# A change to a kernel

A Trainium2 kernel in raw Bass. Each change is traced through the code before it is run; then its result is given, and at the end why.

## The inputs

From the reference program:

~~~python
D_MODEL = 1024
BATCH = 1
SEQ = 256
DEPTH = 2
N_EVEN = (DEPTH + 1) // 2
N_ODD = DEPTH // 2
SB_HEADS = 8
SB_HEAD_DIM = 64
SB_WIDTH = SB_HEADS * SB_HEAD_DIM
Q_BLOCK = 128
CONV_WIDTH = D_MODEL // 2
CONV_KERNEL = 31
EVEN_IN = 3 * SB_WIDTH + 2 * CONV_WIDTH
EVEN_MIX = SB_WIDTH + CONV_WIDTH
POOL_WINDOWS = (2, 4, 8, 16)
POOL_GROUP = D_MODEL // len(POOL_WINDOWS)
N_EXPERTS = 64
TOP_K = 8
N_GROUPS = 8
TOPK_GROUPS = 4
EXPERT_FF = 256
SHARED_FF = 256
ROUTED_SCALE = 2.5
MOE_BLOCK = 256
EPS = 1e-6
kernel_name = "hybrid_sb_conformer_pool_moe_adaln"
_drawn_inputs = setup_inputs
def setup_inputs(seed: int = 0) -> dict:
    key = jax.random.key(seed)
    ks = jax.random.split(key, 26)
    f32 = jnp.float32
    D = D_MODEL
    nrm = lambda k, shape, fan: jax.random.normal(k, shape, f32) * (fan ** -0.5)
    rnd = lambda k, shape, s: s * jax.random.normal(k, shape, f32)
    return {
        "x": jax.random.normal(ks[0], (BATCH, SEQ, D), f32),
        "c": jax.random.normal(ks[1], (BATCH, D), f32),
        "ada_w": rnd(ks[2], (DEPTH, D, 6 * D), 0.01),
        "ada_b": rnd(ks[3], (DEPTH, 6 * D), 0.02),
        "norm1_g": 1.0 + rnd(ks[4], (DEPTH, D), 0.05),
        "norm2_g": 1.0 + rnd(ks[5], (DEPTH, D), 0.05),
        "ev_w_in": nrm(ks[6], (N_EVEN, D, EVEN_IN), D),
        "ev_dw_w": nrm(ks[7], (N_EVEN, CONV_KERNEL, 1, CONV_WIDTH), CONV_KERNEL),
        "ev_dw_b": rnd(ks[8], (N_EVEN, CONV_WIDTH), 0.02),
        "ev_ln_g": 1.0 + rnd(ks[9], (N_EVEN, CONV_WIDTH), 0.05),
        "ev_ln_b": rnd(ks[10], (N_EVEN, CONV_WIDTH), 0.02),
        "ev_w_out": nrm(ks[11], (N_EVEN, EVEN_MIX, D), EVEN_MIX),
        "od_w_in": nrm(ks[12], (N_ODD, D, D), D),
        "od_w_grp": nrm(ks[13], (N_ODD, len(POOL_WINDOWS), POOL_GROUP, POOL_GROUP), POOL_GROUP),
        "od_scale": 1.0 + rnd(ks[14], (N_ODD, D), 0.1),
        "od_w_out": nrm(ks[15], (N_ODD, D, D), D),
        "moe_w_router": nrm(ks[16], (DEPTH, D, N_EXPERTS), D),
        "moe_bias": rnd(ks[17], (DEPTH, N_EXPERTS), 0.01),
        "moe_w1": nrm(ks[18], (DEPTH, N_EXPERTS, D, EXPERT_FF), D),
        "moe_w3": nrm(ks[19], (DEPTH, N_EXPERTS, D, EXPERT_FF), D),
        "moe_w2": nrm(ks[20], (DEPTH, N_EXPERTS, EXPERT_FF, D), EXPERT_FF),
        "sh_w1": nrm(ks[21], (DEPTH, D, SHARED_FF), D),
        "sh_w3": nrm(ks[22], (DEPTH, D, SHARED_FF), D),
        "sh_w2": nrm(ks[23], (DEPTH, SHARED_FF, D), SHARED_FF),
        "final_g": 1.0 + rnd(ks[24], (D,), 0.05),
    }
def setup_inputs(seed=0):
    import zlib
    import numpy as np
    out = dict(_drawn_inputs(seed))
    spreads = {}
    factors = {'norm1_g': 2.785, 'ev_dw_b': 5.718, 'ev_ln_g': 4.267, 'ev_ln_b': 19.397}
    for name, (base, spread) in spreads.items():
        noise = np.random.default_rng([zlib.crc32(name.encode()), seed]).standard_normal(out[name].shape)
        drawn = base * np.exp(spread * noise) if base else spread * noise
        out[name] = __import__('jax').numpy.asarray(drawn.astype(out[name].dtype))
    for name, factor in factors.items():
        out[name] = (out[name] * factor).astype(out[name].dtype)
    return out
~~~

## The kernel

This version passes the check below. Parts that the changes do not touch are left out, as marked.

~~~python
from contextlib import ExitStack
import concourse.bass as bass
from concourse import mybir
F32 = mybir.dt.float32
F32R = mybir.dt.float32r
I32 = mybir.dt.int32
ALU = mybir.AluOpType
ACT = mybir.ActivationFunctionType
AX_X = mybir.AxisListType.X
P = 128
D = 1024
T = 256
TC = T // P
KD = D // P
HEADS, DH = 8, 64
# ... lines 16 to 21 left out
PADP = 16
E = 64
GROUPS, PER = 8, 8
TOPG = 4
FF = 256
# ... lines 27 to 29 left out
BLK = 64
NBLK = T // BLK
PAIRS = E // 2
ADA = 6 * D
UNIT = 2048
NSLOT = 12
UC = UNIT // KD
ADAC = ADA // PAIRS
HB = 256
TW = P + 4
LOG0 = 23
LIST = 64
V_C, V_G1, V_G2, V_OS, V_DW, V_DB, V_LG, V_LB, V_N = 0, 8, 24, 40, 48, 172, 176, 180, 184
class Chain:
    def __init__(self, eng, sem):
        self.eng, self.sem, self.n = eng, sem, 0
    def step(self, ins):
        ins.then_inc(self.sem, 1)
        self.n += 1
        return self.n
    def wait(self, upto=None):
        self.eng.wait_ge(self.sem, self.n if upto is None else upto)
def trunk(nc, x_d, vec_d, ada_w, ada_b, ev_w_in, ev_w_out, od_w_in, od_w_grp, od_w_out,
          w_router, moe_bias, w1, w3, w2, s1, s3, s2, final_g, out_d):
    with ExitStack() as ctx:
        def sb(name, shape, dt=F32, where=ctx):
            return where.enter_context(nc.sbuf_tensor(name, shape, dt))
        def sem(name):
            return ctx.enter_context(nc.semaphore(name))
        PS = ctx.enter_context(nc.psum_tensor("PS", [P, 8, 512], F32))
        ring = sb("ring", [P, NSLOT, UNIT])
        x = sb("x", [P, TC, D])
        xn = sb("xn", [P, TC, D])
# ... lines 63 to 69 left out
        scl = sb("scl", [P, 2, KD])
        shf = sb("shf", [P, 2, KD])
# ... lines 72 to 75 left out
        before = sb("before", [P, P])
        ones = sb("ones", [P, P])
        slotno = sb("slotno", [P, E])
        idcol = sb("idcol", [P, 2, 4])
# ... lines 80 to 96 left out
        up = sb("up", [P, KD, PADP + T], where=mixer)
# ... lines 98 to 102 left out
        xh = sb("xh", [P, TC, KD, P], F32R)
        xl = sb("xl", [P, TC, KD, P], F32R)
# ... lines 105 to 107 left out
        xg = xn[:].rearrange("p b (k s) -> p b k s", s=P)
        hot = sb("hot", [P, 2, TC, P], F32R)
        idw = sb("idw", [P, 2, TC, TW], F32R)
        hotT = sb("hotT", [P, TC, TW], F32R)
        wslot = sb("wslot", [P, 1])
        hid = sb("hid", [P, FF])
        hidT = sb("hidT", [P, 2, P])
        yh = sb("yh", [P, D], F32R)
        yl = sb("yl", [P, D], F32R)
# ... lines 117 to 123 left out
        wsp = sb("wsp", [P, TC, 2, E], F32R)
# ... lines 125 to 132 left out
        where = sb("where", [P, TC, 1 + NBLK * E])
        need = sb("need", [P, 8])
        rank = sb("rank", [P, 4])
        pick = sb("pick", [P, 3, LIST])
        ctlf = sb("ctlf", [P, 2 * LIST + 1])
        ctl = sb("ctl", [P, 2 * LIST + 1], I32)
# ... lines 139 to 147 left out
        dve_step = sem("dve_step")
# ... lines 149 to 202 left out
        list_filled = sem("list_filled")
# ... lines 204 to 208 left out
        class Flow:
            def __init__(self, tag):
                self.base = 0
                self.hot_ready = sem(f"{tag}_hot_ready")
                self.gather_filled = sem(f"{tag}_gather_filled")
                self.gather_taken = sem(f"{tag}_gather_taken")
                self.turn_filled = sem(f"{tag}_turn_filled")
                self.turn_taken = sem(f"{tag}_turn_taken")
                self.up_filled = sem(f"{tag}_up_filled")
                self.silu_ready = sem(f"{tag}_silu_ready")
                self.hidden_ready = sem(f"{tag}_hidden_ready")
                self.hidT_filled = sem(f"{tag}_hidT_filled")
                self.hidT_taken = sem(f"{tag}_hidT_taken")
                self.down_filled = sem(f"{tag}_down_filled")
                self.y_high = sem(f"{tag}_y_high")
                self.y_split = sem(f"{tag}_y_split")
# ... lines 225 to 234 stand in the diff
        ADA_FOLDS = [0, 2, 4, 6] + list(range(8, 16))
        ADA_ROWS = [1, 3, 5, 7] + list(range(16, 24))
        even_in = [("in", 0, i) for i in (8, 9, 6, 7, 4, 5, 2, 3, 0, 1)]
        even_units = ([("ada", 0, i) for i in range(8)]
                      + [unit for i in range(8) for unit in (even_in[i], ("ada", 0, 8 + i))] + even_in[8:]
# ... lines 240 to 244 left out
        occupant = [None] * NSLOT
# ... lines 246 to 260 left out
        for l, units in enumerate((even_units, odd_units)):
            rows, ins_seen = [], 0
            for n, unit in enumerate(units):
                s = (first_slot[l] + n) % NSLOT
                uses[s] += 1
                rows.append((unit, s, 16 * uses[s], occupant[s]))
                at[unit] = (s, 16 * uses[s])
                occupant[s] = last_use(unit, ins_seen)
                ins_seen += unit[0] == "in"
            schedule.append(rows)
            expert_uses.append(list(uses))
            before_experts = list(occupant)
# ... lines 273 to 279 stand in the diff
                return ada_w[l].rearrange("(p k) n -> p k n", k=KD)[:, :, i * UC:(i + 1) * UC]
            if kind == "in":
                w = ev_w_in if l == 0 else od_w_in
                return w.rearrange("(p k) n -> p k n", k=KD)[:, :, i * UC:(i + 1) * UC]
# ... lines 284 to 289 left out
        def slot_view(s, rows):
            return ring[:, s, :].rearrange("p (k n) -> p k n", k=rows)
        def piece_bank(i):
            return PS[:, (0, 1, 5, 6)[i % 4], 0:T]
        block = ctx.enter_context(nc.Block())
        @block.sync
        def _(sp):
            sp.dma_start(x[:], x_d.rearrange("(c p) d -> p c d", p=P)).then_inc(x_landed, 16)
# ... lines 298 to 304 stand in the diff
            def load_pair(l, par, it=None, prev=None):
                f = main[l]
                for hf, i in PAIR_ORDER:
                    s = 6 * par + 3 * hf + i
                    if it is None:
                        wait_occupant(prev[s])
                        e = 2 * par + hf
                    else:
                        e = it * 4 + (2 * par + hf)
                        sp.wait_ge(f.up_filled if i < 2 else f.down_filled, it * 2 + (par - 1))
                    sp.dma_start(ring[:, s, :],
                                 (w1, w3, w2)[i][l, bass.ds(e, 1)].rearrange("o (p k) n -> p (o k n)", p=P)
                                 ).then_inc(landed[s], 16)
            def load_ada_next(pair, par, first):
                if not first:
                    sp.wait_ge(adab_used, pair - 1)
                sp.dma_start(adab[par].rearrange("p (k n) -> p k n", k=KD),
                             ada_w[1].rearrange("(p k) n -> p k n", k=KD)[:, :, bass.ds(pair * ADAC, ADAC)]
                             ).then_inc(adab_landed[par], 16)
            for l in range(2):
                rows = schedule[l]
                for unit, s, _, who in rows[:-1]:
                    wait_occupant(who)
                    dst = ring[:, s, :] if unit[0] == "shared" else slot_view(s, 2 if unit[0] == "out" else KD)
                    sp.dma_start(dst, unit_source(unit)).then_inc(landed[s], 16)
                prev = rows[-1]
                for par in range(2):
                    load_pair(l, par, prev=prev)
                if l == 0:
                    sp.wait_ge(split_ready, 1)
                    sp.wait_ge(shared_filled, 1)
                    for j in range(2):
                        load_ada_next(j, j, True)
                with sp.Fori(1, PAIRS // 2) as it:
                    for par in range(2):
# ... lines 340 to 356 stand in the diff
            made = [0]
            def const(ins):
                ins.then_inc(pool_const, 1)
                made[0] += 1
                pool.wait_ge(pool_const, made[0])
            def put(dst, cmp, base, pattern, mult, fill=0.0):
                const(nc.gpsimd.affine_select(out=dst, in_=dst, compare_op=cmp, fill=fill, base=base,
                                              pattern=pattern, channel_multiplier=mult))
# ... lines 365 to 371 left out
            put(before[:], ALU.is_gt, 0, [[1, P]], -1)
            const(nc.gpsimd.memset(ones[:], 1.0))
            const(nc.gpsimd.memset(mean_w[:], 1.0 / CW))
            const(nc.gpsimd.memset(mask[:], 1.0))
            put(mask[:, 0:P], ALU.is_gt, 0, [[1, P]], -1)
            put(mask[:, 2 * P:3 * P], ALU.is_gt, 0, [[1, P]], -1)
            const(nc.gpsimd.memset(negmask[:], -1.0))
            put(negmask[:, 0:P], ALU.is_gt, 0, [[1, P]], -1)
            put(negmask[:, 2 * P:3 * P], ALU.is_gt, 0, [[1, P]], -1)
            const(nc.gpsimd.memset(u[:, :, 0:PADC], 0.0))
            const(nc.gpsimd.iota(slotno[:], pattern=[[1, E]], base=0, channel_multiplier=0,
                                allow_small_or_imprecise_dtypes=True))
            const(nc.gpsimd.iota(idcol[:, 0, :], pattern=[[0, 4]], base=0, channel_multiplier=1,
                                allow_small_or_imprecise_dtypes=True))
            const(nc.gpsimd.iota(idcol[:, 1, :], pattern=[[E, 4]], base=1 + E, channel_multiplier=1,
# ... lines 387 to 407 left out
        def _(act):
# ... lines 409 to 417 left out
            def square_sums(n):
# ... lines 419 to 424 left out
                own.wait()
                nc.scalar.activation(stat[:, 2:4], stat[:, 0:2], ACT.Sqrt, bias=eps[:, 0:1]).then_inc(rms_ready, 1)
            def modulate(n):
# ... lines 428 to 431 left out
                for k in range(KD):
                    act.wait_ge(xT_filled, KD * n + 2 * (k // 2) + 2)
                    nc.scalar.activation(hT[:, k, :], PS[:, k // 2, (k % 2) * HB:(k % 2) * HB + HB], ACT.Identity,
                                         scale=scl[:, n % 2, k:k + 1], bias=shf[:, n % 2, k:k + 1]
# ... lines 436 to 442 left out
            nc.scalar.activation(cond[:], vec[:, V_C:V_C + KD], ACT.Silu).then_inc(cond_ready, 1)
# ... lines 444 to 459 left out
            for b in range(2):
# ... lines 461 to 467 left out
                own.wait()
                own.step(nc.scalar.activation(lg[:], lg[:], ACT.Exp, scale=-1.0))
                own.wait()
                nc.scalar.activation(lg[:], lg[:], ACT.Ln, bias=1.0).then_inc(softplus_ready, 1)
# ... lines 472 to 481 left out
            nc.scalar.activation(PS[:, 6, HB:2 * HB], PS[:, 6, 0:T], ACT.Sqrt, bias=eps[:, 0:1]).then_inc(ln_root, 1)
            act.wait_ge(ln_ready, 1)
            for m in range(MC):
                nc.scalar.activation(mixT[:, 4 + m, :], sig[:, m, :], ACT.Silu, scale=vec[:, V_LG + m:V_LG + m + 1],
                                     bias=vec[:, V_LB + m:V_LB + m + 1]).then_inc(conv_mix, 1)
            def gather_out(f, pr, par, j):
                act.wait_ge(f.gather_filled, (pr + f.base) * 2 + (j + 1))
                for k in range(4 * j, 4 * j + 4):
# ... lines 490 to 507 stand in the diff
                act.wait_ge(logits_filled, l + 1)
                nc.scalar.activation(sc[:], PS[:, 6, 0:TC * E].rearrange("p (c e) -> p c e", c=TC), ACT.Sigmoid
                                     ).then_inc(scores_ready, 1)
                act.wait_ge(shared_filled, l + 1)
                nc.scalar.activation(shs, PS[:, 4, :], ACT.Silu).then_inc(shared_silu, 1)
# ... lines 513 to 542 stand in the diff
            act.wait_ge(xn_ready, 4)
            square_sums(2)
            modulate(2)
            for i in range(KD):
                act.wait_ge(proj_filled, len(PIECES) + i + 1)
                if i == 0:
                    act.wait_ge(pool_consts, 1)
                nc.scalar.copy(up[:, i, PADP:], piece_bank(i)).then_inc(proj_taken, 1)
            for i in range(KD):
                act.wait_ge(grp_filled, i + 1)
                nc.scalar.activation(mixT[:, i, :], piece_bank(i), ACT.Copy, scale=vec[:, V_OS + i:V_OS + i + 1]
# ... lines 554 to 563 left out
        def _(dve):
            own = Chain(dve, dve_step)
            V = nc.vector
            def scale_x(n):
                dve.wait_ge(rms_ready, n + 1)
                own.step(V.reciprocal(stat[:, 0:2], stat[:, 2:4]))
                own.wait()
# ... lines 571 to 574 left out
            def split_x(l):
                for c in range(TC):
                    src = x[:, c, :].rearrange("p (q k) -> p k q", k=KD)
                    own.step(V.tensor_scalar(xh[:, c, :, :], src, stat[:, c:c + 1], None, ALU.mult))
                    own.wait()
# ... lines 580 to 582 left out
            def fold_ada(i):
# ... lines 584 to 588 left out
                part = PS[:, 4, (done % 2) * HB:(done % 2) * HB + UC]
                if done >= 2:
                    dve.wait_ge(ada_used, done - 1)
                for k in range(KD):
                    if k:
                        own.wait()
# ... lines 595 to 612 left out
            def residual(l, which):
# ... lines 614 to 621 left out
                for c in range(TC):
                    for h in range(2):
                        cols = slice(h * 512, (h + 1) * 512)
                        own.wait(own.n if (c, h) == (1, 1) else own.n - 3 + 2 * c + h)
                        ins = V.tensor_tensor(x[:, c, cols], x[:, c, cols], xn[:, c, cols], ALU.add)
                ins.then_inc(xn_ready, 1)
            def route(l):
                dve.wait_ge(scores_ready, l + 1)
                own.step(V.tensor_tensor(bz[:], sc[:], biasr[:, l:l + 1, :].to_broadcast([P, TC, E]), ALU.add))
                own.wait()
# ... lines 632 to 635 left out
                own.wait()
                own.step(V.tensor_tensor(gsc[:], top[:, :, 0], top[:, :, 1], ALU.add))
                own.wait()
                for c in range(TC):
# ... lines 640 to 644 left out
                    own.wait()
                    own.step(V.tensor_tensor(geq[:, cs, :], geq[:, cs, :], lower[:], ALU.mult))
                own.wait()
                own.step(V.tensor_tensor(gcmp[:], gcmp[:], geq[:], ALU.add))
                own.wait()
                own.step(V.tensor_reduce(grank[:], gcmp[:], AX_X, ALU.add))
                own.wait()
                own.step(V.tensor_scalar(grank[:], grank[:], TOPG - 0.5, None, ALU.is_lt))
                own.wait()
                own.step(V.tensor_scalar(goff[:], grank[:], BIG, -BIG, ALU.mult, ALU.add))
                own.wait()
# ... lines 656 to 658 left out
                own.wait()
                own.step(V.tensor_tensor(bz_g, bz_g, goff[:].unsqueeze(2).to_broadcast(by_group), ALU.add))
                own.wait()
                for c in range(TC):
                    own.step(V.max(t8[:, c, :], bz[:, c, :]))
                own.wait()
                for c in range(TC):
                    own.step(V.match_replace(bz2[:, c, :], t8[:, c, :], bz[:, c, :], -3e38))
                own.wait()
# ... lines 668 to 676 left out
                own.wait()
                own.step(V.tensor_reduce(wsum[:], wts[:], AX_X, ALU.add))
                own.wait()
                own.step(V.reciprocal(wsum[:], wsum[:]))
                own.wait()
# ... lines 682 to 684 left out
                own.wait()
                own.step(V.tensor_copy(wsp[:, :, 0, :], wts[:]))
                own.wait()
                own.step(V.tensor_tensor(wsp[:, :, 1, :], wts[:], wsp[:, :, 0, :].bitcast(F32), ALU.subtract))
                dve.wait_ge(pos_filled, l + 1)
                w0 = where[:, :, 1:1 + E]
                own.step(V.scalar_tensor_tensor(out=w0, in0=PS[:, 6, HB:HB + TC * E].rearrange("p (c e) -> p c e", c=TC),
                                                scalar=1.0, in1=sel[:], op0=ALU.add, op1=ALU.mult))
                own.step(V.memset(where[:, :, 0:1], -1.0))
                own.wait()
                own.step(V.tensor_scalar(w0, w0, -1.0, None, ALU.add))
                own.wait()
            def block_list(l):
                own.step(V.tensor_copy(need[0:E, 6:7], PS[0:E, 6, HB + P:HB + P + 1]))
                for b in range(1, NBLK):
                    own.step(V.tensor_scalar(where[:, :, 1 + b * E:1 + (b + 1) * E], where[:, :, 1:1 + E],
                                             -float(BLK * b), None, ALU.add))
                own.wait()
                own.step(V.tensor_scalar(need[0:E, 0:3], blkno[0:E, 0:3], need[0:E, 6:7], None, ALU.is_lt))
                own.step(V.memset(need[0:E, 3:4], 0.0))
                own.wait()
                own.step(V.tensor_copy(need[0:E, 4:5], need[0:E, 0:1]))
                V.tensor_tensor(need[0:E, 5:6], need[0:E, 0:1], need[0:E, 1:2], ALU.add).then_inc(need_ready, 1)
                dve.wait_ge(rank_filled, l + 1)
                own.step(V.scalar_tensor_tensor(out=rank[0:E, 0:3], in0=PS[0:E, 4, 0:3], scalar=1.0,
                                                in1=need[0:E, 0:3], op0=ALU.add, op1=ALU.mult))
                own.wait()
                own.step(V.tensor_scalar(rank[0:E, 0:3], rank[0:E, 0:3], -1.0, None, ALU.add))
                own.wait()
                for b in range(3):
# ... lines 715 to 721 stand in the diff
            def one_hot(f, pr, par, wait_turn):
                if wait_turn:
                    dve.wait_ge(f.turn_filled, pr + (f.base - 1))
                for c in range(TC):
                    for hf in range(2):
                        V.tensor_scalar(hot[:, par, c, hf * BLK:(hf + 1) * BLK], slotno[:],
                                        where[:, c, bass.ds(pr * 2 + (1 + hf), 1)], None, ALU.is_equal)
                for c in range(TC):
                    ins = V.tensor_copy(idw[:, par, c, P:TW].rearrange("p (s e) -> p s e", s=2),
# ... lines 731 to 763 stand in the diff
                wv = adab[par].rearrange("p (k n) -> p k n", k=KD)
                cols = acc[:, bass.ds(pr * ADAC, ADAC)]
                for k in range(KD):
                    if k:
                        dve.wait_ge(ada_step, pr * (KD - 1) + k)
                    ins = V.scalar_tensor_tensor(out=cols if k == KD - 1 else adat[:], in0=wv[:, k, :],
                                                 scalar=cond[:, k:k + 1], in1=cols if k == 0 else adat[:],
                                                 op0=ALU.mult, op1=ALU.add)
                    ins.then_inc(ada_step if k < KD - 1 else adab_used, 1)
            def moe(l):
                f = main[l]
                scale_x(2 * l + 1)
                route(l)
                one_hot(f, 0, 0, False)
                one_hot(f, 1, 1, False)
                dve.wait_ge(shared_silu, l + 1)
# ... lines 780 to 811 stand in the diff
            fold_ada(0)
            scale_x(0)
            fold_ada(2)
            fold_ada(4)
# ... lines 816 to 823 left out
            for m in range(MC):
                dve.wait_ge(proj_taken, m + 1)
                dve.wait_ge(proj_filled, 4 + m + 1)
                V.tensor_tensor(u[:, m, PADC:], piece_bank(4 + m), sig[:, m, :], ALU.mult).then_inc(conv_in, 1)
            dve.wait_ge(conv_in, MC)
            def conv_tap(j):
                for m in range(MC):
                    y = PS[:, 2 + m // 2, (m % 2) * HB:(m % 2) * HB + HB]
                    tap = vec[:, V_DW + m * TAPS + j:V_DW + m * TAPS + j + 1]
                    if j == 0:
                        own.step(V.tensor_scalar(y, u[:, m, 0:T], tap, vec[:, V_DB + m:V_DB + m + 1], ALU.mult, ALU.add))
                    else:
                        own.wait(taps_at[m])
                        ins = V.scalar_tensor_tensor(out=y, in0=u[:, m, j:j + T], scalar=tap, in1=y,
                                                     op0=ALU.mult, op1=ALU.add)
# ... lines 839 to 844 left out
            def log_gates(b):
                dve.wait_ge(softplus_ready, b + 1)
                own.step(V.scalar_tensor_tensor(out=lg[:], in0=zs[:], scalar=0.0, in1=lg[:], op0=ALU.max, op1=ALU.add))
                own.wait()
                V.tensor_tensor(lg[:], lg[:], negmask[:].unsqueeze(1).to_broadcast([P, 4, 384]), ALU.mult
                                ).then_inc(logm_ready, 1)
            def exponents(b):
                for hh in range(4):
                    h = 4 * b + hh
                    dve.wait_ge(suffix_filled, h + 1)
                    V.tensor_tensor(zs[:, hh, :], zs[:, hh, :], PS[:, h % 2, 0:384], ALU.add).then_inc(suffix_taken, 1)
            def probabilities(b):
                dve.wait_ge(exp_ready, b + 1)
                V.scalar_tensor_tensor(out=zs[:], in0=zs[:], scalar=1.0,
                                       in1=mask[:].unsqueeze(1).to_broadcast([P, 4, 384]),
                                       op0=ALU.min, op1=ALU.mult).then_inc(probs_ready, 1)
# ... lines 861 to 885 left out
            own.wait()
# ... lines 887 to 896 left out
            for m in range(KD):
# ... lines 898 to 900 left out
                for n in range(g + 1):
                    lo = 1 if n == 0 else 2 ** (n + 1)
                    own.step(V.tensor_tensor(win[:, n, lo:], src[:, lo:], src[:, lo - step:PADP + T - step], ALU.add))
                    own.wait()
# ... lines 905 to 909 left out
                own.wait()
# ... lines 911 to 917 left out
            for c in range(TC):
                own.step(V.tensor_scalar(xn[:, c, :], x[:, c, :], stat[:, c:c + 1], None, ALU.mult))
                own.wait()
                V.tensor_tensor(x[:, c, :], xn[:, c, :], acc[:, 0:D], ALU.mult).then_inc(xn_ready, 1)
        @block.tensor
        def _(pe):
            M = nc.tensor.matmul
# ... lines 925 to 982 left out
            def gather(f, par, j, bank_free):
                if bank_free:
                    pe.wait_ge(*bank_free)
                for k in range(4 * j, 4 * j + 4):
                    o, n = (k % 4) * P, 0
                    for c in range(TC):
                        for part in (xh, xl):
                            ins = M(PS[:, 7, o:o + P], part[:, c, k, :], hot[:, par, c, :],
                                    start=(n == 0), stop=(n == 3))
                            n += 1
                ins.then_inc(f.gather_filled, 1)
            def up(f, par, experts, freed=()):
                for slots in experts:
                    for _, sm, val in slots[0:2]:
                        pe.wait_ge(sm, val)
                for k in range(KD):
                    for hf, slots in enumerate(experts):
                        rows = slice(hf * BLK, (hf + 1) * BLK)
                        s = slots[0][0]
                        w13 = ring[:, s:s + 2, :].rearrange("p j (k n) -> p j k n", k=KD)
                        ins = M(PS[rows, 6, :], xg[:, par, k, rows], w13[:, :, k, :], start=(k == 0), stop=(k == KD - 1))
                        if k == 0 and hf < len(freed):
                            ins.then_inc(freed[hf], 1)
                ins.then_inc(f.up_filled, 1)
            def turn_hidden(f, hidden_at):
                pe.wait_ge(f.hidden_ready, hidden_at)
                for m in range(2):
                    ins = nc.tensor.transpose(PS[:, 6, m * P:(m + 1) * P], hid[:, m::2], ident[:])
                ins.then_inc(f.hidT_filled, 1)
            def turn(f, par, gather_at, freed=None):
                pe.wait_ge(f.gather_taken, gather_at)
                for c in range(TC):
                    ins = M(PS[:, 7, c * HB:c * HB + TW], hot[:, par, c, :], idw[:, par, c, :],
                            start=True, stop=True)
                    if freed is not None and c == 0:
                        ins.then_inc(freed, 1)
                ins.then_inc(f.turn_filled, 1)
            def down(f, experts, hidden_at):
                pe.wait_ge(f.hidT_taken, hidden_at)
                for slots in experts:
                    pe.wait_ge(slots[2][1], slots[2][2])
                for h in range(2):
                    for j in range(2):
                        for hf, slots in enumerate(experts):
                            rows = slice(hf * BLK, (hf + 1) * BLK)
                            ins = M(PS[rows, 4 + h, :], hidT[:, j, rows],
# ... lines 1029 to 1045 stand in the diff
                pe.wait_ge(hT_ready, KD * (n + 1))
                if l == 0:
                    pe.wait_ge(small_landed, 16 * 4)
                else:
                    pe.wait_ge(router_landed, 16)
                for c in range(TC):
                    for k in range(KD):
                        ins = M(PS[:, 6, c * E:(c + 1) * E], hT[:, k, c * P:(c + 1) * P], wr[:, k, :],
                                start=(k == 0), stop=(k == KD - 1))
                ins.then_inc(logits_filled, 1)
                for j in range(2):
                    s = landed_wait(("shared", l, j))
                    wv = slot_view(s, KD)
                    for m in range(2):
                        for k in range(KD):
                            ins = M(PS[:, 4 + j, m * HB:(m + 1) * HB], wv[:, k, m::2], hT[:, k, :],
# ... lines 1062 to 1067 left out
                for c in range(TC):
                    o = PS[:, 6, HB + c * E:HB + (c + 1) * E]
                    if c:
                        M(o, ones[:], sel[:, 0, :], start=True, stop=False)
                    M(o, before[:], sel[:, c, :], start=(c == 0), stop=True)
                for c in range(TC):
                    ins = M(PS[0:E, 6, HB + P:HB + P + 1], sel[:, c, :], ones[:, 0:1],
                            start=(c == 0), stop=(c == TC - 1))
                ins.then_inc(pos_filled, 1)
                f = main[l]
                B = f.base
                pe.wait_ge(f.hot_ready, B + 1)
                pe.wait_ge(split_ready, l + 1)
                for j in range(2):
                    gather(f, 0, j, (f.gather_taken, 2 * B + 1) if j else None)
# ... lines 1083 to 1085 left out
                for c in range(TC):
                    for h in range(2):
                        for j in range(2):
                            ins = M(PS[:, 2 * c + h, :], shid[:, j, c * P:(c + 1) * P],
                                    wv[:, j, h * 512:(h + 1) * 512], start=(j == 0), stop=(j == 1))
                ins.then_inc(shared_used, 1)
                pe.wait_ge(need_ready, l + 1)
                M(PS[0:E, 4, 0:3], before[0:E, 0:E], need[0:E, 0:3], start=True, stop=False)
                M(PS[0:E, 4, 0:3], ones[0:E, 0:E], need[0:E, 3:6], start=False, stop=True).then_inc(rank_filled, 1)
# ... lines 1095 to 1103 stand in the diff
                        return s, landed[s], (pr - par) * 8 + (16 * expert_uses[l][s] + 16)
                    q = pr + B
# ... lines 1106 to 1125 stand in the diff
                    for par in range(2):
# ... lines 1127 to 1155 stand in the diff
                    wv = slot_view(s, KD)
                    for k in range(KD):
                        ins = M(PS[0:1, bank, h * HB:h * HB + UC], cond[:, k:k + 1], wv[:, k, :],
                                start=(k == 0), stop=(k == KD - 1))
                    ins.then_inc(ada_row_filled, 1)
# ... lines 1161 to 1182 left out
            for b in range(2):
                for h in range(4 * b, 4 * b + 4):
                    if h >= 2:
                        pe.wait_ge(z_taken, h - 1)
                    rows = slice(DH * (h % 2), DH * (h % 2) + DH)
# ... lines 1188 to 1196 left out
                for h in range(4 * b, 4 * b + 4):
# ... lines 1198 to 1203 left out
                    M(o[:, T:T + P], suffix[:], lg[:, hh, T:T + P], start=True, stop=True).then_inc(suffix_filled, 1)
# ... lines 1205 to 1234 left out
            pe.wait_ge(adab_used, PAIRS)
# ... lines 1236 to 1286 left out
~~~

## The check

Each version is built for the chip and then run in the instruction-level simulator with its race detector on. The run must end, and the outputs must be finite and agree with the reference within bounds. A version can fail by a data race, a semaphore race, a deadlock, NaN or inf, wrong values, a read of memory that it has not written, or a refusal by the build. The simulator fills memory that was never written with NaN and refuses most reads of bytes that still belong to an earlier tile.

## Change 1, to the kernel above

~~~diff
--- before.py
+++ after.py
@@ -225,10 +225,9 @@
                 self.slotw_ready = sem(f"{tag}_slotw_ready")
                 self.scattered = sem(f"{tag}_scattered")
         main = [Flow(f"main{l}") for l in range(2)]
-        more = [Flow(f"more{l}") for l in range(2)]
         more_up_free = [sem(f"more{l}_up_free") for l in range(2)]
         more_down_free = [sem(f"more{l}_down_free") for l in range(2)]
-        more_landed = [[sem(f"more{l}_landed{s}") for s in range(3)] for l in range(2)]
+        more_landed = [[sem(f"more{l}_landed{s}") for s in range(6)] for l in range(2)]
         PIECES = ([("gate", m) for m in range(4)] + [("val", m) for m in range(4)]
                   + [("v", i) for i in range(4)] + [("k", m) for m in range(4)] + [("q", m) for m in range(4)])
         NACT_EVEN = 16
@@ -273,7 +272,7 @@
             rows.append(before_experts)
             for s in range(NSLOT):
                 uses[s] += PAIRS // 2
-                occupant[s] = "more" if s < 3 else (main[l].down_filled, PAIRS - 1 if s < 6 else PAIRS)
+                occupant[s] = "more" if s < 6 else (main[l].down_filled, PAIRS)
         def unit_source(unit):
             kind, l, i = unit
             if kind == "ada":
@@ -298,7 +297,7 @@
             last_trips = []
             def wait_occupant(who):
                 if who == "more":
-                    sp.wait_ge(more[0].down_filled, last_trips[0])
+                    sp.wait_ge(main[0].down_filled, last_trips[0] + PAIRS)
                 elif who is not None:
                     sp.wait_ge(*who)
             PAIR_ORDER = ((0, 0), (0, 1), (1, 0), (1, 1), (0, 2), (1, 2))
@@ -340,17 +339,18 @@
                         load_pair(l, par, it)
                         if l == 0:
                             load_ada_next(it * 2 + par, par, False)
-                f = main[l]
                 sp.wait_ge(ctl_ready, l + 1)
-                trips = sp.value_load(ctl[0:1, 0:1], min_val=1, max_val=LIST)
+                trips = sp.value_load(ctl[0:1, 0:1], min_val=1, max_val=LIST // 4)
                 last_trips.append(trips)
                 with sp.Fori(0, trips) as i:
-                    e = sp.value_load(ctl[0:1, bass.ds(i + (1 + LIST), 1)], min_val=0, max_val=E - 1)
-                    for n, w in enumerate((w1, w3, w2)):
-                        if n != 1:
-                            sp.wait_ge((more_up_free if n == 0 else more_down_free)[l], i + 1)
-                        sp.dma_start(ring[:, n, :], w[l, bass.ds(e, 1)].rearrange("o (p k) n -> p (o k n)", p=P)
-                                     ).then_inc(more_landed[l][n], 16)
+                    both = [sp.value_load(ctl[0:1, bass.ds(i * 2 + (1 + LIST + hf), 1)], min_val=0, max_val=E - 1)
+                            for hf in range(2)]
+                    for hf, n in PAIR_ORDER:
+                        s = 3 * hf + n
+                        sp.wait_ge((more_down_free if n == 2 else more_up_free)[l], i + 1)
+                        sp.dma_start(ring[:, s, :],
+                                     (w1, w3, w2)[n][l, bass.ds(both[hf], 1)].rearrange("o (p k) n -> p (o k n)", p=P)
+                                     ).then_inc(more_landed[l][s], 16)
             sp.wait_ge(stored, 16 * TC)
         @block.gpsimd
         def _(pool):
@@ -490,18 +490,24 @@
                     ins = nc.scalar.activation(xg[:, par, k, :], PS[:, 7, (k % 4) * P:(k % 4 + 1) * P],
                                                ACT.Identity, scale=scl[:, 1, k:k + 1], bias=shf[:, 1, k:k + 1])
                 ins.then_inc(f.gather_taken, 1)
-            def silu(f, pr, rows=P):
+            def more_gather_out(f, filled, j):
+                act.wait_ge(f.gather_filled, filled)
+                for k in range(4 * j, 4 * j + 4):
+                    ins = nc.scalar.activation(xg[:, 0, k, :], PS[:, 7, (k % 4) * P:(k % 4 + 1) * P],
+                                               ACT.Identity, scale=scl[:, 1, k:k + 1], bias=shf[:, 1, k:k + 1])
+                ins.then_inc(f.gather_taken, 1)
+            def silu(f, pr):
                 act.wait_ge(f.up_filled, pr + (f.base + 1))
-                nc.scalar.activation(hid[0:rows, :], PS[0:rows, 6, 0:FF], ACT.Silu).then_inc(f.silu_ready, 1)
+                nc.scalar.activation(hid[:], PS[:, 6, 0:FF], ACT.Silu).then_inc(f.silu_ready, 1)
             def turn_out(f, pr):
                 act.wait_ge(f.turn_filled, pr + (f.base + 1))
                 nc.scalar.copy(hotT[:], PS[:, 7, :].rearrange("p (c n) -> p c n", c=TC)[:, :, 0:TW]
                                ).then_inc(f.turn_taken, 1)
-            def y_high(f, pr, rows=P):
+            def y_high(f, pr):
                 act.wait_ge(f.down_filled, pr + (f.base + 1))
                 act.wait_ge(f.slotw_ready, pr + (f.base + 1))
-                nc.scalar.activation(yh[0:rows, :].rearrange("p (b n) -> p b n", b=2), PS[0:rows, 4:6, :], ACT.Copy,
-                                     scale=wslot[0:rows, 0:1]).then_inc(f.y_high, 1)
+                nc.scalar.activation(yh[:].rearrange("p (b n) -> p b n", b=2), PS[:, 4:6, :], ACT.Copy,
+                                     scale=wslot[:, 0:1]).then_inc(f.y_high, 1)
             def moe(l):
                 square_sums(2 * l + 1)
                 modulate(2 * l + 1)
@@ -513,30 +519,23 @@
                 f = main[l]
                 for j in range(2):
                     gather_out(f, 0, 0, j)
-                def pair(pr, par, last=False):
+                def pair(pr, par):
                     silu(f, pr)
-                    if not last:
-                        for j in range(2):
-                            gather_out(f, pr + 1, 1 - par, j)
+                    for j in range(2):
+                        gather_out(f, pr + 1, 1 - par, j)
                     turn_out(f, pr)
                     y_high(f, pr)
-                with act.Fori(0, PAIRS // 2 - 1) as it:
+                with act.Fori(0, PAIRS // 2) as it:
                     for par in range(2):
                         pair(it * 2 + par, par)
-                pair(PAIRS - 2, 0)
-                pair(PAIRS - 1, 1, last=True)
-                g = more[l]
                 act.wait_ge(ctl_ready, l + 1)
-                trips = act.value_load(ctl[0:1, 0:1], min_val=1, max_val=LIST)
+                trips = act.value_load(ctl[0:1, 0:1], min_val=1, max_val=LIST // 4)
                 with act.Fori(0, trips) as i:
-                    act.wait_ge(g.gather_filled, i + 1)
-                    for k in range(KD):
-                        ins = nc.scalar.activation(xg[:, 0, k, 0:BLK], PS[:, 7, k * BLK:(k + 1) * BLK], ACT.Identity,
-                                                   scale=scl[:, 1, k:k + 1], bias=shf[:, 1, k:k + 1])
-                    ins.then_inc(g.gather_taken, 1)
-                    silu(g, i, BLK)
-                    turn_out(g, i)
-                    y_high(g, i, BLK)
+                    silu(f, i + PAIRS)
+                    turn_out(f, i + PAIRS)
+                    y_high(f, i + PAIRS)
+                    for j in range(2):
+                        more_gather_out(f, i * 2 + (2 * PAIRS + 3 + j), j)
             copy_gates(0)
             act.wait_ge(xn_ready, 2)
             moe(0)
@@ -715,7 +714,9 @@
                     ins = V.tensor_scalar(pick[0:E, b, :], slotno[0:E, :], rank[0:E, b:b + 1], None, ALU.is_equal)
                 ins.then_inc(pick_ready, 1)
                 dve.wait_ge(list_filled, l + 1)
-                own.step(V.tensor_reduce(ctlf[0:1, 0:1], PS[0:1, 4, 256:259], AX_X, ALU.add))
+                own.step(V.tensor_scalar(ctlf[0:1, 1:1 + LIST // 2], PS[0:1, 4, 8:8 + LIST:2], 0.5, None, ALU.is_gt))
+                own.wait()
+                own.step(V.tensor_reduce(ctlf[0:1, 0:1], ctlf[0:1, 1:1 + LIST // 2], AX_X, ALU.add))
                 own.wait()
                 own.step(V.tensor_scalar(ctl[0:1, 0:1], ctlf[0:1, 0:1], 1.0, None, ALU.max))
                 V.tensor_copy(ctl[0:1, 1:1 + 2 * LIST], PS[0:1, 4, 8:8 + 2 * LIST]).then_inc(ctl_ready, 1)
@@ -731,33 +732,32 @@
                                         wsp[:, c, :, bass.ds(pr * 2, 2)].bitcast(F32))
                 ins.then_inc(f.hot_ready, 1)
             def one_hot_more(f, i):
-                code = dve.value_load(ctl[0:1, bass.ds(i + 1, 1)], min_val=0, max_val=NBLK * E)
-                e = dve.value_load(ctl[0:1, bass.ds(i + (1 + LIST), 1)], min_val=0, max_val=E - 1)
-                for c in range(TC):
-                    V.tensor_scalar(hot[:, 0, c, 0:BLK], slotno[:], where[:, c, bass.ds(code, 1)], None, ALU.is_equal)
-                for c in range(TC):
-                    ins = V.tensor_copy(idw[:, 0, c, P:TW].rearrange("p (s e) -> p s e", s=2)[:, :, 0:1],
-                                        wsp[:, c, :, bass.ds(e, 1)].bitcast(F32))
+                for hf in range(2):
+                    code = dve.value_load(ctl[0:1, bass.ds(i * 2 + (1 + hf), 1)], min_val=0, max_val=NBLK * E)
+                    e = dve.value_load(ctl[0:1, bass.ds(i * 2 + (1 + LIST + hf), 1)], min_val=0, max_val=E - 1)
+                    for c in range(TC):
+                        V.tensor_scalar(hot[:, 0, c, hf * BLK:(hf + 1) * BLK], slotno[:],
+                                        where[:, c, bass.ds(code, 1)], None, ALU.is_equal)
+                    for c in range(TC):
+                        ins = V.tensor_copy(idw[:, 0, c, P:TW].rearrange("p (s e) -> p s e", s=2)[:, :, hf:hf + 1],
+                                            wsp[:, c, :, bass.ds(e, 1)].bitcast(F32))
                 ins.then_inc(f.hot_ready, 1)
-            def hidden(f, pr, rows=P):
+            def hidden(f, pr):
                 dve.wait_ge(f.silu_ready, pr + (f.base + 1))
-                V.tensor_tensor(hid[0:rows, :], PS[0:rows, 6, FF:2 * FF], hid[0:rows, :], ALU.mult
-                                ).then_inc(f.hidden_ready, 1)
+                V.tensor_tensor(hid[:], PS[:, 6, FF:2 * FF], hid[:], ALU.mult).then_inc(f.hidden_ready, 1)
                 dve.wait_ge(f.hidT_filled, pr + (f.base + 1))
-                V.tensor_copy(hidT[:, :, 0:rows], PS[:, 6, 0:2 * P].rearrange("p (m s) -> p m s", m=2)[:, :, 0:rows]
-                              ).then_inc(f.hidT_taken, 1)
-            def slot_weights(f, pr, halves=2):
+                V.tensor_copy(hidT[:], PS[:, 6, 0:2 * P].rearrange("p (m s) -> p m s", m=2)).then_inc(f.hidT_taken, 1)
+            def slot_weights(f, pr):
                 dve.wait_ge(f.turn_taken, pr + (f.base + 1))
-                for hf in range(halves):
+                for hf in range(2):
                     rows = slice(hf * BLK, (hf + 1) * BLK)
                     parts = hotT[rows, :, P + hf:TW:2].bitcast(F32)
                     ins = V.tensor_reduce(wslot[rows, :], parts, mybir.AxisListType.XY, ALU.add)
                 ins.then_inc(f.slotw_ready, 1)
-            def y_low(f, pr, rows=P):
+            def y_low(f, pr):
                 dve.wait_ge(f.y_high, pr + (f.base + 1))
-                V.scalar_tensor_tensor(out=yl[0:rows, :].rearrange("p (b n) -> p b n", b=2), in0=PS[0:rows, 4:6, :],
-                                       scalar=wslot[0:rows, 0:1],
-                                       in1=yh[0:rows, :].bitcast(F32).rearrange("p (b n) -> p b n", b=2),
+                V.scalar_tensor_tensor(out=yl[:].rearrange("p (b n) -> p b n", b=2), in0=PS[:, 4:6, :],
+                                       scalar=wslot[:, 0:1], in1=yh[:].bitcast(F32).rearrange("p (b n) -> p b n", b=2),
                                        op0=ALU.mult, op1=ALU.subtract).then_inc(f.y_split, 1)
             def fold_ada_next(pr, par):
                 dve.wait_ge(adab_landed[par], (pr - par) * 8 + 16)
@@ -780,32 +780,33 @@
                 V.tensor_tensor(shid.rearrange("p m t -> p (m t)"), PS[:, 5, :], shs, ALU.mult
                                 ).then_inc(shared_hidden, 1)
                 block_list(l)
-                def pair(pr, par, more_to_come=True):
+                def pair(pr, par, pairs_left=2):
                     hidden(f, pr)
                     if l == 0:
                         fold_ada_next(pr, par)
                     slot_weights(f, pr)
-                    if more_to_come:
+                    if pairs_left > 1:
                         one_hot(f, pr + 2, par, True)
+                    elif pairs_left == 1:
+                        dve.wait_ge(f.turn_filled, pr + 1)
+                        one_hot_more(f, 0)
                     y_low(f, pr)
                 if l == 0:
                     dve.wait_ge(bias_landed[1], 16)
                 with dve.Fori(0, PAIRS // 2 - 1) as it:
                     for par in range(2):
                         pair(it * 2 + par, par)
-                pair(PAIRS - 2, 0, False)
-                pair(PAIRS - 1, 1, False)
-                g = more[l]
-                trips = dve.value_load(ctl[0:1, 0:1], min_val=1, max_val=LIST)
-                dve.wait_ge(f.turn_filled, PAIRS + f.base)
-                own.step(V.memset(hot[:, 0, :, BLK:P].bitcast(F32), 0.0))
-                own.wait()
+                pair(PAIRS - 2, 0, 1)
+                pair(PAIRS - 1, 1, 0)
+                trips = dve.value_load(ctl[0:1, 0:1], min_val=1, max_val=LIST // 4)
                 with dve.Fori(0, trips) as i:
-                    one_hot_more(g, i)
-                    hidden(g, i, BLK)
-                    slot_weights(g, i, 1)
-                    y_low(g, i, BLK)
-                dve.wait_ge(g.scattered, trips)
+                    hidden(f, i + PAIRS)
+                    slot_weights(f, i + PAIRS)
+                    dve.wait_ge(f.turn_filled, i + (PAIRS + 1))
+                    one_hot_more(f, i + 1)
+                    y_low(f, i + PAIRS)
+                dve.wait_ge(f.scattered, trips + PAIRS)
+                dve.wait_ge(f.gather_taken, trips * 2 + (2 * PAIRS + 2))
                 residual(l, 1)
             dve.wait_ge(cond_ready, 1)
             dve.wait_ge(bias_landed[0], 16)
@@ -1029,17 +1030,26 @@
                                     slot_view(slots[2][0], 2)[:, j, h * 512:(h + 1) * 512],
                                     start=(j == 0), stop=(j == 1))
                 ins.then_inc(f.down_filled, 1)
-            def scatter(f, split_at, rows=P, freed=None):
+            def scatter(f, split_at):
                 pe.wait_ge(f.y_split, split_at)
                 for c in range(TC):
                     for h in range(2):
                         for part in (yh, yl):
-                            ins = M(PS[:, 2 * c + h, :], hotT[0:rows, c, 0:P], part[0:rows, h * 512:(h + 1) * 512],
+                            ins = M(PS[:, 2 * c + h, :], hotT[:, c, 0:P], part[:, h * 512:(h + 1) * 512],
                                     start=False, stop=False, skip_group_check=True)
+                ins.then_inc(f.scattered, 1)
+            def more_gather(f, j, freed=None):
+                for k in range(4 * j, 4 * j + 4):
+                    o, n = (k % 4) * P, 0
+                    for c in range(TC):
+                        for part in (xh, xl):
+                            ins = M(PS[:, 7, o:o + P], part[:, c, k, :], hot[:, 0, c, 0:P],
+                                    start=(n == 0), stop=(n == 3))
                             if freed is not None:
                                 ins.then_inc(freed, 1)
                                 freed = None
-                ins.then_inc(f.scattered, 1)
+                            n += 1
+                ins.then_inc(f.gather_filled, 1)
             def moe(l):
                 n = 2 * l + 1
                 transposes(n)
@@ -1095,9 +1105,9 @@
                 pe.wait_ge(pick_ready, l + 1)
                 for t in range(2):
                     for b in range(3):
-                        M(PS[0:1, 4, 8 + t * LIST:8 + (t + 1) * LIST], idcol[0:E, 1 - t, b:b + 1], pick[0:E, b, :],
-                          start=(b == 0), stop=(b == 2))
-                M(PS[0:1, 4, 256:259], ones[0:E, 0:1], need[0:E, 0:3], start=True, stop=True).then_inc(list_filled, 1)
+                        ins = M(PS[0:1, 4, 8 + t * LIST:8 + (t + 1) * LIST], idcol[0:E, 1 - t, b:b + 1], pick[0:E, b, :],
+                                start=(b == 0), stop=(b == 2))
+                ins.then_inc(list_filled, 1)
                 def pair(pr, par, first=False, last=False):
                     def slot(hf, i):
                         s = 6 * par + 3 * hf + i
@@ -1106,20 +1116,16 @@
                     experts = [[slot(hf, i) for i in range(3)] for hf in range(2)]
                     pe.wait_ge(f.gather_taken, q * 2 + 2)
                     up(f, par, experts, (more_up_free[l], more_down_free[l]) if last else ())
-                    if not last:
-                        pe.wait_ge(f.hot_ready, q + 2)
-                        gather(f, 1 - par, 0, None if first else (f.turn_taken, q))
+                    pe.wait_ge(f.hot_ready, q + 2)
+                    gather(f, 1 - par, 0, None if first else (f.turn_taken, q))
                     if not first:
                         scatter(f, q)
                     turn_hidden(f, q + 1)
-                    if not last:
-                        gather(f, 1 - par, 1, (f.gather_taken, q * 2 + 3))
+                    gather(f, 1 - par, 1, (f.gather_taken, q * 2 + 3))
                     if first:
                         pe.wait_ge(ctl_ready, l + 1)
                     down(f, experts, q + 1)
-                    if last:
-                        pe.wait_ge(f.turn_taken, q)
-                    turn(f, par, q * 2 + (2 if last else 4))
+                    turn(f, par, q * 2 + 4)
                 pair(0, 0, first=True)
                 pair(1, 1)
                 with pe.Fori(1, PAIRS // 2 - 1) as it:
@@ -1127,29 +1133,23 @@
                         pair(it * 2 + par, par)
                 pair(PAIRS - 2, 0)
                 pair(PAIRS - 1, 1, last=True)
-                scatter(f, B + PAIRS)
-                g = more[l]
-                trips = pe.value_load(ctl[0:1, 0:1], min_val=1, max_val=LIST)
-                pe.wait_ge(f.turn_taken, B + PAIRS)
+                trips = pe.value_load(ctl[0:1, 0:1], min_val=1, max_val=LIST // 4)
                 with pe.Fori(0, trips) as i:
-                    def slot(n):
-                        return n, more_landed[l][n], i * 16 + 16
-                    pe.wait_ge(g.hot_ready, i + 1)
-                    for k in range(KD):
-                        n = 0
-                        for c in range(TC):
-                            for part in (xh, xl):
-                                ins = M(PS[:, 7, k * BLK:(k + 1) * BLK], part[:, c, k, :], hot[:, 0, c, 0:BLK],
-                                        start=(n == 0), stop=(n == 3))
-                                n += 1
-                    ins.then_inc(g.gather_filled, 1)
-                    pe.wait_ge(g.gather_taken, i + 1)
-                    experts = [[slot(n) for n in range(3)]]
-                    up(g, 0, experts)
-                    turn(g, 0, i + 1, more_up_free[l])
-                    turn_hidden(g, i + 1)
-                    down(g, experts, i + 1)
-                    scatter(g, i + 1, BLK, more_down_free[l])
+                    experts = [[(3 * hf + n, more_landed[l][3 * hf + n], i * 16 + 16) for n in range(3)]
+                               for hf in range(2)]
+                    pe.wait_ge(f.gather_taken, i * 2 + (2 * PAIRS + 2))
+                    up(f, 0, experts)
+                    scatter(f, i + PAIRS)
+                    turn(f, 0, i * 2 + (2 * PAIRS + 2), more_up_free[l])
+                    turn_hidden(f, i + (PAIRS + 1))
+                    down(f, experts, i + (PAIRS + 1))
+                    pe.wait_ge(f.hot_ready, i + (PAIRS + 2))
+                    pe.wait_ge(f.turn_taken, i + (PAIRS + 1))
+                    more_gather(f, 0, more_down_free[l])
+                    pe.wait_ge(f.gather_taken, i * 2 + (2 * PAIRS + 3))
+                    more_gather(f, 1)
+                scatter(f, trips + PAIRS)
+                pe.wait_ge(f.gather_taken, trips * 2 + (2 * PAIRS + 2))
             def ada_rows(units, bank):
                 for h, i in enumerate(units):
                     s = landed_wait(("ada", 0, i))
~~~

### Trace

1. The diff, hunk by hunk.
 - Flow set: `more` is removed; `more_landed` grows from 3 to 6 semaphores per layer.
 - Occupants: slots 0..5 become `"more"`; the others wait for `down_filled` at PAIRS (32).
 - `wait_occupant`: waits for `main[0].down_filled` at `last_trips[0] + PAIRS`.
 - SP overflow loop: two experts per trip into ring slots 0..5; trip bound 16.
 - ACT: `silu` and `y_high` at full rows; new `more_gather_out`; the pair loop covers all 32 pairs; the overflow loop uses `main[l]`.
 - DVE `block_list`: trips counted from even list entries.
 - DVE helpers: `one_hot_more` fills both halves of `hot[:, 0]` and `idw[:, 0]`; the others lose `rows`.
 - DVE `moe`: `one_hot_more(f, 0)` in pair 30, `one_hot_more(f, i + 1)` per trip, new final waits.
 - PE: `scatter` loses `freed`; new `more_gather` on bank 7; the `ones` matmul into bank 4 columns 256:259 is gone; the pair loses its `last` cases; the overflow loop is rewritten.

2. Trip count. `idcol[:, 1, :]` has base `1 + E`, so a used entry's code is at least 65 and an unused one is 0. Ranks run through block 1, then 2, then 3 without gaps, because `need` columns 4 and 5 add the earlier blocks' totals. Are even positions then enough? `8:8 + LIST:2` gives 32 elements, matching `ctlf[0:1, 1:1 + LIST // 2]`, and counting those above 0.5 gives ceil(n/2). There are 256·8 = 2048 assignments, and an extra block needs at least 65 tokens for one or 129 for two, so n is at most 31 and trips at most 16 = `LIST // 4`. The PSUM operand is a single fp32 VectorE input, which the Trainium skill's PSUM page permits. `own.wait()` stands before the reduce and before the max. The scratch region `ctlf[1:33]` is written just before its read.

3. `list_filled` moves to the matmul t=1, b=2, the last in order. The t=1 start clears bank 4's bits only after the t=0 group has ended, so no partial sum is lost. Nothing printed reads 256:259 any more.

4. Counts at the end of the main pairs (base 0). `hot_ready`: 2 initial, 30 from pairs 0..29, and one from pair 30, making 33. PE pair 31 waits `q + 2` = 33. Could pair 30 block? DVE waits `turn_filled` 31, which is `turn` of pair 30 on PE; that waits `gather_taken` 64, which ACT supplies by gathering pair 31 inside its pair 30. PE reaches the wait for 33 only after that turn. It closes. Overwriting `hot[:, 0]` and `idw[:, 0]` is held by the same `turn_filled` wait, since `turn` is their last reader there.

5. Pair 31 on PE: gather j=0 of parity 0 after `turn_taken` 31, scatter(31) after `y_split` 31, gather j=1 after `gather_taken` 65, and `turn` after 66. ACT pair 31 waits `gather_filled` 65 and 66 in `gather_out(f, 32, 0, j)`. PE produces 2 + 32·2 = 66. Equal.

6. Overflow trip i=0. PE waits `gather_taken` 66; `up` makes `up_filled` 33; scatter waits `y_split` 32 (y_low of pair 31); `turn` waits 66. Does `turn` overwrite bank 7 before ACT has copied the turn of pair 31? `y_split` 32 follows `slotw_ready` 32, which follows `turn_taken` 32, and scatter waits for it first. Then `turn_hidden` waits `hidden_ready` 33, `down` waits `hidT_taken` 33, and PE waits `hot_ready` 34 and `turn_taken` 33 before more_gather 0. `gather_filled` becomes 67; PE waits `gather_taken` 67, and more_gather 1 gives 68. ACT waits `i * 2 + (2 * PAIRS + 3 + j)` = 67, 68. The next trip's first wait is 68. These agree.

7. Middle trip i=1: `up_filled` 34, scatter at 33, hidden 34, `hot_ready` 35, gather 69 and 70. DVE's `one_hot_more(f, 2)` gives 33 + 2 = 35. Last trip i=trips−1: `gather_taken` ends at 2·trips + 66, which is the final wait on both DVE and PE. `scattered` has 31 from the pairs, one per trip and one final, totalling trips + 32, the value DVE waits for.

8. Is there a cycle in the new loop order? ACT does silu, turn_out, y_high, then both gathers. PE's `turn` needs no new ACT result; `turn_hidden` needs silu and DVE's product; `hot_ready` needs DVE slot_weights, hence turn_out, already possible. y_high needs `down_filled`, which precedes more_gather on PE. DVE's `y_low` comes after `one_hot_more`, so `hot_ready` does not wait for y_high. No cycle appears.

9. Buffer reuse in the loop. `hotT` is rewritten after `turn_filled`; `turn` follows the scatter that read it, and TensorE matmuls complete in program order by the Trainium skill's TensorE page. `yh` and `yl` are rewritten after `down_filled`, also after that scatter. Banks 4 and 5: scatter's `y_split` wait shows that both y_high and y_low have read. Bank 6: the previous `hidT_taken` precedes `up`. `wslot`: the next slot_weights waits for `turn_taken`, which follows `turn` on PE and so the scatter that had waited for y_low's `y_split`, and y_low had waited for y_high. `xg[:, 0]` is refilled after y_high, whose `down_filled` follows `up`.

10. Ring slots. Trip 0 loads 0..5 after both free semaphores reach 1, raised by the first two matmuls of `up` in pair 31, later than `down` of pair 30, the last reader of parity 0. Pair 31 reads slots 6..11. For trip 1, `turn`'s first matmul raises `more_up_free` after `up` finished with slots 0, 1, 3, 4; more_gather's first matmul raises `more_down_free` after `down` read 2 and 5. Each slot has its own `more_landed`, waited at `i * 16 + 16`, and the next DMA there is issued only after use, so no two loads share a count in flight. Later units in slots 0..5 wait `down_filled` at trips + 32, equal to its final count.

11. The speculative entry. At i=trips−1 DVE loads entries 2·trips and 2·trips+1, both zero. `where` column 0 is −1.0, so the one-hots are all zero, and expert 0 is in range. The largest `ctl` index is 32 + 1 + 64 + 1 = 98, under 129. The gathered rows are finite and never enter `up`. Does their late write into `xg`, which is `xn`, race with `residual`? `dve.wait_ge(f.gather_taken, trips * 2 + (2 * PAIRS + 2))` orders it, and the reads of `xh`, `xl` and `hot` with it.

12. An odd n leaves an empty second half: zero `hot` columns give weight zero, and zero times finite values scatters zero. The removed memset of `hot[:, 0, :, BLK:P]` is replaced by the hf=1 write. Weights for rows of half hf come from `P + hf:TW:2`, matching the `hf:hf + 1` columns written. With n=0, trips is 1 and all is zero.

13. DVE's early `value_load` of `ctl` in pair 30: DVE has passed `y_high` of pair 0, which follows `down`, which follows PE's `ctl_ready` wait, so the writes are complete. Rewriting `ctl` in layer 1 follows `scattered`, hence every SP load of that list. The remaining pool lines are left out; the verdict does not rest on them.

14. Weighing: every count, reuse and bound traced closes. The riskiest new access is the speculative gather into `xg` beside `residual`, closed by DVE's final `gather_taken` wait. The forecast is a pass, with some doubt left for lines not printed.

Verdict before the run: it passes the check (chance of passing: 87 in 100).

### Result

The version passed the check. It also gave the right result on a Trainium2 chip.

## Why change 1 passed

A near version failed with a data race:

~~~text
RaceCondition: Single-core race (core 0)
WRITE(xn) without proper synchronization with prior op WRITE(xn) which is Activation instruction #460, but this WRITE is only synchronized with Activation instructions through #459.
Prior Instruction I-807 : ACT Activation wait:S[main0_gather_filled]>=R[Activation_tmp_804] out=[dt.float32@xn_set+512:[[2048, 128], [1, 128]]] in=[dt.float32@PS_set+3584:[[4096, 128], [1, 128]], dt.float32@shf_set+12:[[16, 128], [1, 1]], dt.float32@scl_set+12:[[16, 128], [1, 1]], 0] func=ActivationFunctionType.Identity 
[cut]
~~~

From that version to this one:

~~~diff
--- before.py
+++ after.py
@@ -807,4 +807,5 @@
                     y_low(f, i + PAIRS)
                 dve.wait_ge(f.scattered, trips + PAIRS)
+                dve.wait_ge(f.gather_taken, trips * 2 + (2 * PAIRS + 2))
                 residual(l, 1)
             dve.wait_ge(cond_ready, 1)
~~~

The weakest place is the end of `dve.Fori(0, trips)`. Every trip gathers for a next one, so the last trip gathers rows that no `up` reads, and `more_gather_out` still writes them into `xg`, a view of `xn`, which `residual` also uses.

`dve.wait_ge(f.scattered, trips + PAIRS)` falls one step short. PE's last scatter follows `more_gather(f, 1)`, which waits only `gather_taken` at `i * 2 + (2 * PAIRS + 3)`, that is ACT's j=0 half. The j=1 half is the last increment, bringing `gather_taken` to 2·trips + 66. The added `dve.wait_ge(f.gather_taken, trips * 2 + (2 * PAIRS + 2))` waits for exactly that value.

The near version lacks that line alone. Its message names a prior ACT write of `xn` at `xn_set+512`, read from `PS_set+3584`: k=4 of parity 0 and bank 7, the first activation of j=1. Synchronization through #459 fits the end of j=0. The instruction that makes the later `WRITE(xn)` is cut from the message, and the lines of `residual` before its reads of `xn` are left out; the write is likely among them, since `residual(l, 1)` follows the added wait. PE's own final `gather_taken` wait does not order DVE.

The rule, that a write must be ordered after an earlier engine's write to the same bytes, comes from the message; the counts come from the code.

The trace in hindsight. Step 11 decided it: it asked whether the late gather into `xg` races with `residual` and closed it with the right wait. Step 7 supplies the value, 2·trips + 66. Step 11 does not say why `scattered` alone is too weak; the near version's run shows that it is.

Two slips, both in step 1. It says that the other DVE helpers lose `rows`, but `slot_weights` loses `halves`. It also says "the pair loses its `last` cases". The flag still selects `(more_up_free[l], more_down_free[l]) if last else ()`, as step 10 relies on.

Recounted and sound: n at most 31 and trips at most 16, `hot_ready` 33, `gather_filled` 66, `scattered` trips + 32, index 98. Step 13 leaves the pool lines open; the pass settles them for the tested inputs.

To carry over. When a loop is changed to prepare its next trip in advance, find the last trip's unused writes and check that whoever reuses the buffer waits for the final increment of that writer, not for a consumer that trails only part of it.
